# A change to a kernel

A Trainium2 kernel in raw Bass. Each change is traced through the code before it is run; then its result is given, and at the end why.

## The inputs

From the reference program:

~~~python
D_MODEL = 1024
BATCH = 1
SEQ = 1024
DEPTH = 1
CHUNK = 64
BLOCK_Q = 128
N_BRANCH = 4
HEAD_DIM = 64
BRANCH_HEADS = 4
BRANCH_WIDTH = BRANCH_HEADS * HEAD_DIM
LRU_WIDTH = BRANCH_WIDTH
LRU_BLOCKS = BRANCH_HEADS
LRU_BLOCK = LRU_WIDTH // LRU_BLOCKS
LRU_C = 8.0
CONV_W = 4
SB_HEADS = BRANCH_HEADS
SB_WIDTH = BRANCH_WIDTH
GDN_HEADS = BRANCH_HEADS
GDN_WIDTH = BRANCH_WIDTH
RW_HEADS = BRANCH_HEADS
RW_WIDTH = BRANCH_WIDTH
W_LORA = 32
A_LORA = 32
G_LORA = 64
RW_LN_EPS = 64e-5
FFN_DIM = 2816
FFN_CONV_W = 3
EPS = 1e-6
LRU_IN = (LRU_WIDTH, LRU_WIDTH)
SB_IN = (SB_WIDTH, SB_WIDTH, SB_WIDTH)
GDN_IN = (GDN_WIDTH, GDN_WIDTH, GDN_WIDTH, GDN_WIDTH, GDN_HEADS, GDN_HEADS)
RW_IN = (RW_WIDTH, RW_WIDTH, RW_WIDTH, W_LORA, A_LORA, G_LORA)
MIXER_IN = (sum(LRU_IN), sum(SB_IN), sum(GDN_IN), sum(RW_IN))
IN_DIM = sum(MIXER_IN)
kernel_name = "hybrid_gated_parallel_mixer_trunk"
~~~

The reference program's inputs, by name, type and shape:

~~~text
x: float32 [1, 1024, 1024]
c: float32 [1, 1024]
norm1_g: float32 [1, 1024]
norm2_g: float32 [1, 1024]
final_g: float32 [1024]
w_ada: float32 [1, 1024, 6144]
b_ada: float32 [1, 6144]
w_in: float32 [1, 1024, 3208]
lru_conv_w: float32 [1, 4, 256]
lru_conv_b: float32 [1, 256]
lru_w_r: float32 [1, 4, 64, 64]
lru_b_r: float32 [1, 256]
lru_w_i: float32 [1, 4, 64, 64]
lru_b_i: float32 [1, 256]
lru_lambda: float32 [1, 256]
gdn_conv_w: float32 [1, 4, 768]
gdn_a_log: float32 [1, 4]
gdn_dt_bias: float32 [1, 4]
gdn_norm_g: float32 [1, 64]
rw_mu: float32 [1, 896]
rw_w0: float32 [1, 256]
rw_w_up: float32 [1, 32, 256]
rw_a0: float32 [1, 256]
rw_a_up: float32 [1, 32, 256]
rw_g_up: float32 [1, 64, 256]
rw_k_k: float32 [1, 256]
rw_k_a: float32 [1, 256]
rw_r_k: float32 [1, 4, 64]
rw_ln_g: float32 [1, 256]
rw_ln_b: float32 [1, 256]
w_branch: float32 [1, 4, 256, 1024]
w_gate: float32 [1, 4, 1024, 1024]
b_gate: float32 [1, 4, 1024]
w_out: float32 [1, 1024, 1024]
ffn_w_gate: float32 [1, 1024, 2816]
ffn_w_up: float32 [1, 1024, 2816]
ffn_conv_w: float32 [1, 3, 2816]
ffn_w_down: float32 [1, 2816, 1024]
~~~

## The kernel

This version passes the check below. Parts that the changes do not touch are left out, as marked.

~~~python
from contextlib import ExitStack
import numpy as np
import concourse.bass as bass
from concourse import mybir
F32 = mybir.dt.float32
F32R = mybir.dt.float32r
ALU = mybir.AluOpType
ACT = mybir.ActivationFunctionType
P = 128
D = 1024
S = 1024
KT = D // P
HALF = 512
NB = S // P
EPS = 1e-6
RW_LN_EPS = 64e-5
HEAD = 64
# ... lines 18 to 49 left out
for _i in range(NB):
# ... lines 51 to 56 left out
    for _kind, _k in _jobs:
# ... lines 58 to 62 left out
        JOBS[_i].append((_kind, _k, UNIT[_unit], _at))
    _q = _end
assert _q == 4 * NB and U_MIX + len(U_KIND) == U_BR
# ... lines 66 to 99 stand in the diff
                  "d4.0 lo1.3 d4.1 lo4.0 d4.2 lo4.1 d4.3 lo4.2 lo4.3 d3.0 d3.1 d3.2 d3.3 lo3.0 lo3.1 lo3.2 lo3.3 "
                  "e6.0 e6.1 e6.2 e6.3 e7.0 e7.1 e7.2 e7.3 lo6.0 lo6.1 lo6.2 lo6.3 lo7.0 lo7.1 lo7.2 lo7.3"),
    "h2_functions": " ".join(f"hi{_n}.{_j}" for _n in ("11", "21", "12", "22", "1", "4", "3", "6", "7") for _j in range(4)),
}
for _group, _labels in NORM2.items():
    EVENTS[_group] = sorted({_l.split(".")[0] for _l in _labels.split()})
    ORDER[_group] = [(_l.split(".")[0], int(_l.split(".")[1])) for _l in _labels.split()]
# ... lines 107 to 119 left out
MSK_TILES = len(MASKS) + len(CHUNK_MASKS) * CHUNK // P
# ... lines 121 to 135 left out
def program(nc, a, out):
    ctx = ExitStack()
    with ctx:
# ... lines 139 to 145 stand in the diff
            if name not in sems:
                sems[name] = ctx.enter_context(nc.semaphore(name))
            return sems[name]
        def done(label, i):
            group = group_of[label]
            assert (label, i) == ORDER[group][emitted[group]], (label, i, ORDER[group][emitted[group]])
            emitted[group] += 1
            return sem(label)
        def at(label, i, nth=None):
            places = [n for n, e in enumerate(ORDER[group_of[label]]) if e == (label, i)]
            return places[-1 if nth is None else nth - 1] + 1
# ... lines 157 to 183 left out
        eps = sb("eps", [P, 2])
# ... lines 185 to 196 left out
        mbank = ctx.enter_context(nc.psum_tensor("mbank", [P, 4, HALF], F32))
        gb = [gbank[:, i, :] for i in range(4)]
        mb = [mbank[:, i, :] for i in range(4)]
        p_scr = nc.dram_tensor("p_scr", (P_TILES, P, S), F32, kind="Internal").ap()
        def m_(name):
            return msk[:, M[name], :]
        def pc(name, j=0):
            b = PAR[name].start + j
            return par[:, b:b + 1]
        mix_scr = nc.dram_tensor("mix_scr", (KT, P, S), F32, kind="Internal").ap()
# ... lines 207 to 219 left out
        rw, gd = {}, {}
# ... lines 221 to 229 left out
        mix = room("mix", S)
# ... lines 231 to 238 left out
        uw, u_all = room("uw", 512), room("u", 512)
# ... lines 240 to 245 left out
        O_COLS = (NB - 1) * P
        o_room = [r_.rearrange("p (t c) -> p t c", t=2) for r_ in (flat[:, 0:2 * O_COLS], flat[:, 2 * S:2 * S + 2 * O_COLS])]
        GATE_TILE = 8
        def t2(ap):
            return ap.rearrange("p (t c) -> p t c", c=P)
        def t4(ap):
            return ap.rearrange("p (t c) -> p t c", c=P)
        def t64(ap):
            return ap.rearrange("p (h c) -> p h c", c=CHUNK)
        def cm(name):
            return msk[:].rearrange("p m c -> p (m c)")[:, CM[name]:CM[name] + CHUNK]
        def over4(name):
            return cm(name).rearrange("p (h c) -> p h c", h=1).to_broadcast([P, 4, CHUNK])
# ... lines 259 to 274 left out
        late = over("late", [P, 6, HALF], F32, msk_end - 4 * P * (MSK_TILES - 1))
# ... lines 276 to 305 left out
        def std_weight(n):
            up, gate = raw_in if n & 2 else raw0
# ... lines 308 to 317 left out
        def _(sp):
# ... lines 319 to 382 left out
            def gz_in(i):
# ... lines 384 to 391 stand in the diff
            gz_in(0)
            for n in range(2):
                gate_unit("mix", 0, n)
            for i in range(NB):
                for g in range(UNIT[("mix", i, 1)] + 1 - U_MIX, UNIT[("mix", i + 1, 0)] - U_MIX if i < NB - 1 else len(U_KIND)):
                    gate_unit(*U_KIND[g])
                if i < NB - 1:
                    sp.wait_ge(sem("pblk_read"), i + 1)
                    block_in(i + 1)
                    for n in range(2):
                        gate_unit("mix", i + 1, n)
                    block_out(i)
# ... lines 404 to 410 stand in the diff
            o_in(1)
# ... lines 412 to 418 left out
                    sp.wait_ge(sem("gated"), 4 * NB)
                gate_in(s_ // 2, s_)
            sp.dma_start(fa[:, 4:7, :], mix_scr[4:7].rearrange("t p c -> p t c")).then_inc(sem("mix_in1"), 16)
            sp.wait_ge(sem("o_lo"), 2)
# ... lines 423 to 562 left out
        def _(pe):
# ... lines 564 to 676 left out
                                        fa[:, beta_tile(n), k * P:(k + 1) * P], m_("ident"))
# ... lines 678 to 702 left out
            def gates(i, upto):
                while at_mm[i] < upto:
                    kind, k, u, end = next(job for job in JOBS[i] if job[3] > at_mm[i])
                    n, hf = divmod(k, 2)
                    length = 24 if kind == "raw" else 30
                    q = at_mm[i] - (end - length)
                    if q == 0 and hf == 0:
                        pe.wait_ge(sem("w_split"), u + 1)
                    if q < 24:
                        if q == 0:
                            pe.wait_ge(sem(f"gb{2 * hf}_read"), u)
                        step = min(upto - at_mm[i], 24 - q)
                        mm = gemm(2 * hf, u % 2, hf, h_hi, h_lo, KT, q, q + step)
                        if q + step == 24:
                            mm.then_inc(sem(f"gb{2 * hf}_full"), 1)
                    else:
                        if q == 24 and i * 4 + k == 0:
                            for nm, c_ in (("lru_hi", 2), ("lru_lo", 2), ("sb_hi", 8), ("sb_lo", 8)):
                                pe.wait_ge(sem(nm), c_)
                        elif q == 24:
                            pe.wait_ge(sem("gated"), i * 4 + k)
                        step = min(upto - at_mm[i], 30 - q)
                        mm = gemm(1, u % 2, hf, ra[:, 4 * n:4 * n + 2], ra[:, 4 * n + 2:4 * n + 4], 2, q - 24,
                                  q - 24 + step, KT * P)
                        if q + step == 30:
                            mm.then_inc(sem("gb1_full"), 1)
                    at_mm[i] += step
# ... lines 730 to 779 left out
            def gd_sums(i):
                pe.wait_ge(sem("gd_bb"), at("gd_bb", i))
                pe.wait_ge(sem("gd_ln"), at("gd_ln", i))
# ... lines 783 to 786 left out
                last.then_inc(done("gd_g2", i), 1)
            key_norm(0)
            gates(0, FILL_PRE[2])
            gd_norm(0)
# ... lines 791 to 796 stand in the diff
                chunks = (slice(0, 64), slice(64, 128))
                def heads(bank, lhs, rhs, signal=None, off=0, first=None):
                    for h in range(4):
                        hc = slice(h * 64, h * 64 + 64)
                        for c in chunks:
                            mm = pe.matmul(mb[bank][c, off + h * 64:off + h * 64 + 64], lhs[c, hc],
                                           m_("ident")[c, c] if rhs is None else rhs[c, hc],
                                           start=True if first is None else first and h == 0, stop=True,
# ... lines 805 to 832 stand in the diff
                pe.wait_ge(sem("rw_tl"), at("rw_tl", i))
# ... lines 834 to 842 stand in the diff
                    for c, other in zip(chunks, chunks[::-1]):
                        last = pe.matmul(mb[2 + h % 2][other, 256 + t * 64:320 + t * 64], rw["bm"][r:r + 64, t * P + c.start:t * P + c.stop],
                                         ar_i[r:r + 64, t * 256 + c.start:t * 256 + c.stop], start=True, stop=True)
                last.then_inc(done("rw_p7", i), 1)
                pe.wait_ge(sem("rw_akt"), at("rw_akt", i, 2))
                for h in range(4):
                    r, t = 64 * (h % 2), h // 2
                    for c, other in zip(chunks, chunks[::-1]):
# ... lines 851 to 882 stand in the diff
                    o_, r_ = bank[dst, hc], rhs[src, hc]
# ... lines 884 to 889 left out
                    pe.wait_ge(sem("gd_T"), at("gd_T", i, lv + 1))
# ... lines 891 to 933 left out
                        pe.wait_ge(sem("gd_S"), at("gd_S", i, 4))
                    elif i:
                        pe.wait_ge(sem("gd_S"), at("gd_S", i - 1))
# ... lines 937 to 939 left out
                        pe.wait_ge(sem("uw"), at("uw", i))
# ... lines 941 to 986 left out
                gates(i, FILL_STATE[3])
                to_state(1)
# ... lines 989 to 1003 stand in the diff
            def branch_product(t):
# ... lines 1005 to 1010 left out
                    pe.wait_ge(sem("o_lo"), 3 + br)
                else:
                    pe.wait_ge(sem("gated"), 4 * NB + t - 1)
# ... lines 1014 to 1023 left out
                    pe.wait_ge(sem("rw_rno"), at("rw_rno", NB - 1))
                    pe.wait_ge(sem("rw_o"), at("rw_o", NB - 1))
# ... lines 1026 to 1038 left out
            pe.wait_ge(sem("gated"), 6 * NB - 1)
# ... lines 1040 to 1044 left out
            pe.wait_ge(sem("gated"), 6 * NB)
# ... lines 1046 to 1099 left out
            def std_half(hf):
                nm = ("11", "21") if hf == 0 else ("12", "22")
                for k in range(KT):
                    label = "lo" + nm[k // 4]
# ... lines 1104 to 1221 left out
        def _(act):
# ... lines 1223 to 1239 left out
            for hf in range(2):
                act.activation(fa[:, 9, hf * HALF:(hf + 1) * HALF], mb[hf], ACT.Ln, bias=eps[:, 0:1],
                               scale=1.0 / D).then_inc(sem("ln2"), 1)
# ... lines 1243 to 1256 left out
            def lru_gates(c):
# ... lines 1258 to 1260 left out
                act.activation(fa[:, 13, :], mbank[:, 0:2, :].rearrange("p b s -> p (b s)"), ACT.Sigmoid,
                               bias=pc("lru_br", c)).then_inc(sem("lru_gates"), 1)
                act.activation(fa[:, 14, :], mbank[:, 2:4, :].rearrange("p b s -> p (b s)"), ACT.Sigmoid,
                               bias=pc("lru_bi", c)).then_inc(sem("lru_gates"), 1)
# ... lines 1265 to 1442 left out
                act.wait_ge(sem("rw_p2"), at("rw_p2", i))
# ... lines 1444 to 1446 left out
            def prep_gd_root(i):
                act.wait_ge(sem("gd_g1"), at("gd_g1", i))
                act.activation(gd["rn"], gb[3], ACT.Ln, bias=eps[:, 0:1]).then_inc(done("gd_ln", i), 1)
                act.wait_ge(sem("gd_ln"), at("gd_ln", i))
                act.activation(gd["rn"], gd["rn"], ACT.Exp, scale=-0.5).then_inc(done("gd_rn", i), 1)
            def prep_gd_decay(i):
                act.wait_ge(sem("gd_dtm"), at("gd_dtm", i))
                act.activation(gd["dt"], gd["dt"], ACT.Exp).then_inc(done("gd_dt", i), 1)
            prep_decay(0)
            prep_norms(0)
            gate_raw(2)
# ... lines 1458 to 1463 stand in the diff
                f_state = FILL_OF[i][3]
                mixes = [n for n, job in enumerate(JOBS[i]) if job[0] == "mix"]
                raws = [(job[1], job[3]) for job in JOBS[i][mixes[-1] + 1:]]
                def raw_gates(lo, hi):
                    for q, end in raws:
                        if lo < end <= hi:
                            gate_raw(q)
                def gate_sig(job):
                    n, hf = divmod(job, 2)
                    act.wait_ge(sem(f"gb{2 * hf}_full"), UNIT[("mix", i, n)] + 1)
                    if i * 4 + job:
                        act.wait_ge(sem("gated"), i * 4 + job)
                    act.activation(sig, gb[2 * hf], ACT.Sigmoid, bias=pc("b_gate", 8 * n + i)).then_inc(sem(f"gb{2 * hf}_read"), 1)
# ... lines 1477 to 1496 stand in the diff
                act.wait_ge(sem("r3"), at("r3", i))
                act.activation(uw.rearrange("p (c n) -> p c n", c=2), mbank[:, 0::3, 0:256], ACT.Copy).then_inc(done("uw", i), 1)
                if not FULL[i]:
                    gate_sig(3)
# ... lines 1501 to 1504 left out
                else:
                    act.wait_ge(sem("gb1_full"), 4 * NB)
                    for n in range(2):
                        act.wait_ge(sem(f"o_in{n}"), 16)
                        act.activation(ra[:, 4 * n:4 * n + 2, 0:O_COLS], o_room[n], ACT.Copy).then_inc(sem("o_hi"), 1)
# ... lines 1510 to 1538 stand in the diff
                gate = fa[:, GATE_TILE + t % 4, :]
                act.activation(gate, gate, ACT.Sigmoid).then_inc(sem("gate_set"), 1)
            for t in range(4):
                raw_gate(t)
            for k in range(KT):
                act.wait_ge(sem("mixed"), 2 * k + 2)
                act.activation(h_hi[:, k, :], fa[:, k, :], ACT.Copy).then_inc(sem("mixed_hi"), 1)
# ... lines 1546 to 1735 left out
            def group(i, off, last=False):
# ... lines 1737 to 1810 left out
        def _(dve):
# ... lines 1812 to 1896 left out
            def gdn_conv(u):
# ... lines 1898 to 1903 left out
                for j in range(1, 4):
                    dve.wait_ge(sem("conv_tap"), 3 * t + j)
                    ins = dve.scalar_tensor_tensor(f_[:, j:], e_[:, 0:S - j], pc("gdn_cw", t * 4 + 3 - j), f_[:, j:],
# ... lines 1907 to 1915 left out
            for c in range(2):
# ... lines 1917 to 1926 left out
                for t in range(1, 4):
                    dve.wait_ge(chain, n)
                    ins = dve.scalar_tensor_tensor(u_[:, t:], x_[:, 0:S - t], pc("lru_cw", c * 4 + 3 - t), u_[:, t:],
# ... lines 1930 to 2022 left out
            def did(ins):
                ins.then_inc(ch, 1)
                st["n"] += 1
                return st["n"]
            def after(k):
                if k > st["seen"]:
                    dve.wait_ge(ch, k)
                    st["seen"] = k
            r_, k_, v_ = rw["r"], rw["k"], rw["v"]
# ... lines 2032 to 2038 stand in the diff
                return tk[:, k, 4 * i:4 * i + 4].rearrange("p (h o) -> p h o", o=1).to_broadcast([P, 4, w])
            def prep_keys(i):
                dve.wait_ge(sem("pblk_in"), i * 16 + 16)
                dve.tensor_tensor(t2(rw["kkr"]), t2(k_), over_t(PAR["rw_kk"].start, 2), ALU.mult).then_inc(done("rw_kkr", i), 1)
                for t in range(2):
                    c = slice(t * P, (t + 1) * P)
                    dve.tensor_tensor_scan(rw["gs"][:, c], m_("reset"), rw["sw"][:, c], 0.0, ALU.mult, ALU.add).then_inc(done("rw_gs", i), 1)
# ... lines 2046 to 2074 left out
            def prep_gd(i):
                dve.wait_ge(sem("gd_rn"), at("gd_rn", i))
                dve.tensor_tensor(gd["kn"], gd["acc"][:, 256:512], gd["rn"][:, 256:512], ALU.mult).then_inc(done("gd_kn", i), 1)
                dve.scalar_tensor_tensor(kbq[:, :, 1, :], t2(gd["acc"][:, 0:256]), HEAD ** -0.5, t2(gd["rn"][:, 0:256]),
                                         ALU.mult, ALU.mult).then_inc(done("gd_kq", i), 1)
                dve.wait_ge(sem("gd_g2"), at("gd_g2", i))
# ... lines 2081 to 2086 stand in the diff
            prep_decayed(0)
            prep_tails(0)
            prep_gd(0)
            for i in range(NB):
                ahead = i < NB - 1
                def gated(job):
                    n, hf = divmod(job, 2)
                    dve.wait_ge(sem(f"gb{2 * hf}_read"), UNIT[("mix", i, n)] + 1)
                    dve.wait_ge(sem("gb1_full"), i * 4 + job + 1)
# ... lines 2096 to 2102 stand in the diff
                        after(k)
                        dve.tensor_tensor(m_half, m_half, sig, ALU.add).then_inc(sem("gated"), 1)
                def first_blocks(nm, b_, turned, signal, add):
                    T, TT = b_["T"], b_["TT"]
                    if nm == "gd":
                        did(dve.tensor_tensor(t64(TT), t64(b_["ltr"]), over4("lv1T"), ALU.mult))
                    dve.wait_ge(sem(signal), at(signal, i))
                    if nm == "rw":
                        k1 = did(dve.tensor_tensor(eo(T), turned, eo_mask("lv1"), ALU.mult))
                    else:
                        k1 = did(dve.tensor_tensor(t64(T), turned, over4("lv1"), ALU.mult))
                    after(k1)
                    k2 = did(dve.tensor_tensor(t64(TT), over4("ident"), t64(TT), ALU.add if nm == "rw" else ALU.subtract))
# ... lines 2116 to 2149 stand in the diff
                    dve.wait_ge(sem("inv_Y"), at("inv_Y", i, lv + 1))
                    for nm, b_, bank in (("rw", rw, 0), ("gd", gd, 3)):
                        dve.tensor_tensor(t64(b_["Y"]), t64(mb[bank][:, 0:256]), over4(f"lv{size}"), ALU.mult).then_inc(done(f"{nm}_Ym", i), 1)
                    if lv == 1:
                        if i == 0:
                            gated(0)
                        elif not LATE_MIX[i]:
                            gated(1)
                    if lv == 2 and i and LATE_MIX[i]:
                        gated(1)
# ... lines 2160 to 2166 stand in the diff
                    if lv == 4 and ahead:
                        prep_key_scale(i + 1)
                    if lv < 4:
                        dve.wait_ge(sem("inv_Z"), at("inv_Z", i, lv + 1))
                        for nm, b_, bank in (("rw", rw, mb[1]), ("gd", gd, gb[3])):
                            T = halves(b_["T"], size, 0)
                            dve.tensor_tensor(T, T, halves(bank[:, 0:256], size, 0), ALU.subtract).then_inc(done(f"{nm}_T", i), 1)
# ... lines 2174 to 2179 left out
                    dve.wait_ge(sem("ws"), at("ws", i, par_ + 1))
# ... lines 2181 to 2192 left out
                def o_lo(n, nth, cols, o_):
# ... lines 2194 to 2200 stand in the diff
                else:
                    o_lo(0, 1, slice(0, O_COLS), o_room[0])
# ... lines 2203 to 2209 left out
                if not FULL[i]:
                    gated(3)
# ... lines 2212 to 2241 stand in the diff
            def gate_times_branch(t):
                dve.wait_ge(sem("gate_set"), t + 1)
                dve.wait_ge(sem("br_full"), t + 1)
                dve.tensor_tensor(fa[:, GATE_TILE + t % 4, :], fa[:, GATE_TILE + t % 4, :],
                                  gbank[:, 2 * (t % 2):2 * (t % 2) + 2, :].rearrange("p b s -> p (b s)"), ALU.mult).then_inc(sem("gated"), 1)
# ... lines 2247 to 2250 left out
                dve.wait_ge(sem("gated"), 4 * NB + t + 1)
# ... lines 2252 to 2493 left out
            def last_tile(t, made):
                cw = kept(1)
                def half_conv(hf, tap):
# ... lines 2497 to 2499 left out
                    ins = dve.scalar_tensor_tensor(C[:, a_:b_], G[:, a_ - tap:b_ - tap], cw[2 - tap], C[:, a_:b_], ALU.mult, ALU.add)
# ... lines 2501 to 2525 left out
            def group(i, off, last=False):
# ... lines 2527 to 2637 left out
def host_layout(x):
# ... lines 2639 to 2650 left out
    lru, sbw, gdn, rw = w[:, :512], w[:, 512:1280], w[:, 1280:2312], w[:, 2312:]
# ... lines 2652 to 2660 left out
    gate, up = tiles(x["ffn_w_gate"][0]), tiles(x["ffn_w_up"][0])
# ... lines 2662 to 2697 left out
~~~

## The check

Each version is built for the chip and then run in the instruction-level simulator with its race detector on. The run must end, and the outputs must be finite and agree with the reference within bounds. A version can fail by a data race, a semaphore race, a deadlock, NaN or inf, wrong values, a read of memory that it has not written, or a refusal by the build. The simulator fills memory that was never written with NaN and refuses most reads of bytes that still belong to an earlier tile. The race detector takes semaphore waits and drains, with what follows from them, as order. Queue order serves between TensorE's matmuls and transposes, except in the row-tile case below; on another engine it does not order a compute instruction's write after an earlier compute instruction's read, whatever the distance. It also counts as data races, when nothing orders them, two engines on one PSUM bank and 32-partition quadrant, reads included; two matmuls from different row tiles of one tiling mode into one bank and quadrant; and two Pool instructions in which different Q7 cores both read or both write the same 16 partitions, the cores being counted from each operand's start partition. A wait on an engine's compute instruction covers its earlier compute instructions. Most reads of SBUF or PSUM bytes last written under another tensor's name are refused, padding included.

## Change 1, to the kernel above

~~~diff
--- before.py
+++ after.py
@@ -66,34 +66,38 @@
 FULL = [RAW_PER_BLOCK[_i] == 4 for _i in range(NB)]
 LATE_MIX = [JOBS[_i][0][0] == "raw" for _i in range(NB)]
 FILL_TAIL, FILL_PRE = (6, 12, 18, 24), (48, 64, 76, 92, 110)
-FILL = {False: ((10, 22, 36, 41, 48), (58, 68, 78, 88, 96), 104, (114, 120, 130, 140, 156, 174, 192)),
-        True: ((12, 26, 42, 50, 58), (72, 86, 100, 113, 123), 130, (138, 144, 153, 160, 173, 183, 192)),
-        "first": ((120, 134, 150, 158, 166), (180, 194, 208, 222, 236), 248, (258, 264, 274, 284, 300, 318, 336)),
-        "full": ((10, 22, 38, 43, 50), (64, 78, 92, 106, 116), 122, (130, 140, 152, 168, 184, 200, 216))}
-FILL_OF = [FILL["first" if _i == 0 else "full" if FULL[_i] else LATE_MIX[_i]] for _i in range(NB)]
+FILL = {False: ((20, 44, 62), (73, 83, 93, 103, 113), 124, (136, 146, 158, 170, 192)),
+        True: ((20, 44, 62), (74, 86, 96, 108, 118), 128, (138, 146, 156, 168, 192)),
+        "first": ((130, 152, 170), (182, 194, 208, 222, 236), 248, (258, 268, 282, 298, 336)),
+        "full": ((20, 44, 62), (74, 84, 96, 108, 120), 132, (144, 154, 168, 184, 216)),
+        "last": ((20, 44, 62), (74, 84, 96, 108, 118), 124, (134, 142, 154, 170, 184, 200, 216))}
+FILL_OF = [FILL["first" if _i == 0 else "last" if _i == NB - 1 else "full" if FULL[_i] else LATE_MIX[_i]] for _i in range(NB)]
 E_HALF = float(np.exp(-0.5))
 _INV_P = ["inv_Y", "inv_Z", "inv_ZT"]
 _INV_T = ["rw_Ym", "gd_Ym", "rw_T", "gd_T", "rw_TT", "gd_TT"]
 _SUM = ["rw_s", "gd_s", "rw_Yd", "gd_Yd"]
 EVENTS = {
-    "products": (["rw_p4", "rw_p6", "rw_p5", "rw_p7", "rw_p8", "rw_p3", "rw_r1", "gd_g3", "gd_g4", "gd_g5", "gd_g6"]
+    "products": (["-rw_m1", "-gd_m", "rw_p6", "rw_p5", "rw_p4", "gd_g3", "rw_p7", "rw_p8", "rw_p3", "gd_g5", "-rw_m2", "rw_r1", "gd_g4", "gd_g6"]
                  + _INV_P * 4 + ["inv_Y", "inv_ZT", "r3"]
-                 + ["ws"] + _SUM + ["+rw_p2", "ws", "+gd_g1"] + _SUM + ["+gd_g2", "rw_m1", "gd_m", "rw_m2"]),
-    "functions": (["rw_tokVA", "rw_tokBK", "rw_x", "gd_eg", "uw"]
+                 + ["ws"] + _SUM + ["+rw_p2", "ws", "+gd_g1"] + _SUM + ["+gd_g2"]),
+    "functions": (["rw_tokBK", "rw_tokVA", "-gd_lno", "-gd_rno", "-rw_y2", "gd_eg", "-rw_lno", "-rw_rno", "rw_x", "uw"]
                   + ["+rw_sq", "+rw_ex", "+rw_ex", "+rw_ex", "+rw_dec", "+gd_sq", "+gd_bb", "+rw_ln", "+rw_rn"]
-                  + ["+gd_ln", "+gd_rn", "rw_y", "gd_y2", "+gd_dt", "gd_lno", "gd_rno", "rw_y2", "rw_lno", "rw_rno"]),
-    "values": (["rw_akt", "rw_akt", "rw_ltr", "rw_ltr", "rw_ltr", "rw_bon", "rw_T", "gd_kb", "gd_tok", "gd_tok", "gd_ltr", "gd_qkt", "gd_T"]
+                  + ["+gd_ln", "+gd_rn", "rw_y", "gd_y2", "+gd_dt"]),
+    "values": (["-rw_yc", "rw_akt", "rw_akt", "gd_kb", "-gd_o", "rw_ltr", "rw_ltr", "rw_ltr", "gd_ltr", "gd_qkt", "rw_T", "-rw_o", "rw_bon",
+                "gd_tok", "gd_tok", "gd_T"]
                + _INV_T * 2 + _INV_T[:2] + ["+rw_kkr", "+rw_gs", "+rw_gs"] + _INV_T[2:] + _INV_T
                + ["rw_Ym", "gd_Ym", "+rw_gm", "+rw_k2", "rw_TT", "gd_TT"]
                + ["new_u", "+rw_bonp"] + ["rw_S"] * 4 + ["gd_S"] * 4
                + ["+rw_ar", "+rw_ar", "+rw_km", "new_u", "+rw_bm", "+rw_tl", "+rw_tl"] + ["rw_S"] * 4 + ["gd_S"] * 4
-               + ["+gd_kn", "+gd_kq", "+gd_dtm", "rw_yc", "gd_o", "rw_o"]),
+               + ["gd_oz", "+gd_kn", "+gd_kq", "+gd_dtm"]),
 }
 ORDER = {}
 for _group, _labels in EVENTS.items():
     ORDER[_group] = [(_l[1:], 0) for _l in _labels if _l[0] == "+"]
     for _i in range(NB):
-        ORDER[_group] += [(_l[1:], _i + 1) if _l[0] == "+" else (_l, _i) for _l in _labels if _l[0] != "+" or _i < NB - 1]
+        _shift = {"+": 1, "-": -1}
+        ORDER[_group] += [(_l.lstrip("+-"), _i + _shift.get(_l[0], 0)) for _l in _labels if 0 <= _i + _shift.get(_l[0], 0) < NB]
+    ORDER[_group] += [(_l[1:], NB - 1) for _l in _labels if _l[0] == "-"]
 NORM2 = {
     "h2_values": ("t11.0 t11.1 lo11.0 t11.2 lo11.1 t11.3 lo11.2 t21.0 lo11.3 t21.1 lo21.0 t21.2 lo21.1 t21.3 lo21.2 t12.0 lo21.3 t12.1 lo12.0 "
                   "t12.2 lo12.1 t12.3 lo12.2 t22.0 lo12.3 t22.1 lo22.0 t22.2 lo22.1 t22.3 lo22.2 e1.0 lo22.3 e1.1 lo1.0 e1.2 lo1.1 e1.3 lo1.2 "
@@ -139,7 +143,7 @@
         def sb(name, shape, dt=F32):
             return ctx.enter_context(nc.sbuf_tensor(name, shape, dt))
         sems = {}
-        group_of = {label.lstrip("+"): group for group, labels in EVENTS.items() for label in labels}
+        group_of = {label.lstrip("+-"): group for group, labels in EVENTS.items() for label in labels}
         emitted = {group: 0 for group in EVENTS}
         def sem(name):
             name = group_of.get(name, name)
@@ -384,8 +388,8 @@
                 sp.dma_start(gz.rearrange("p (t c) -> p t c", c=P), p_scr[P_EARLY:, :, i * P:(i + 1) * P].rearrange("t p c -> p t c")).then_inc(sem("gz_in"), 16)
             def block_out(i):
                 sp.wait_ge(sem("gated"), i * 4 + 4)
+                sp.dma_start(mix_scr[i], mix).then_inc(sem("mix_stored"), 16)
                 sp.wait_ge(sem("rw_o"), at("rw_o", i))
-                sp.dma_start(mix_scr[i], mix).then_inc(sem("block_stored"), 16)
                 for o_, t in ((rw["o"], 2), (gd["o"], 0)):
                     sp.dma_start(o_scr[t:t + 2, :, i * P:(i + 1) * P].rearrange("t p c -> p t c"), t2(o_)).then_inc(sem("block_stored"), 16)
             block_in(0)
@@ -404,7 +408,8 @@
                     gz_in(i + 1)
             def o_in(n):
                 sp.dma_start(o_room[n], o_scr[2 * n:2 * n + 2, :, 0:O_COLS].rearrange("t p c -> p t c")).then_inc(sem(f"o_in{n}"), 16)
-            sp.wait_ge(sem("block_stored"), 48 * (NB - 1))
+            sp.wait_ge(sem("mix_stored"), 16 * (NB - 1))
+            sp.wait_ge(sem("block_stored"), 32 * (NB - 1))
             sp.wait_ge(sem("pblk_read"), NB)
             o_in(0)
             sp.wait_ge(sem("rw_p3"), at("rw_p3", NB - 1))
@@ -791,6 +796,15 @@
             gates(0, FILL_PRE[3])
             gd_sums(0)
             gates(0, FILL_PRE[4])
+            def output_sums(i):
+                pe.wait_ge(sem("rw_y"), at("rw_y", i))
+                pe.wait_ge(sem("gd_S"), at("gd_S", i, 8))
+                pe.matmul(mb[0][:, 256:512], m_("bd"), rw["y"], start=True, stop=True).then_inc(done("rw_m1", i), 1)
+                pe.wait_ge(sem("gd_y2"), at("gd_y2", i))
+                pe.matmul(mb[1][:, 256:512], m_("bd"), gd["y2"], start=True, stop=True).then_inc(done("gd_m", i), 1)
+            def output_squares(i):
+                pe.wait_ge(sem("rw_y2"), at("rw_y2", i))
+                pe.matmul(gb[3][:, 256:512], m_("bd"), rw["y2"], start=True, stop=True).then_inc(done("rw_m2", i), 1)
             for i in range(NB):
                 ar_i = ars[i % 2]
                 FILL_S1, FILL_INV, FILL_LAST, FILL_STATE = FILL_OF[i]
@@ -805,28 +819,19 @@
                                            skip_group_check=first is not None)
                     if signal:
                         mm.then_inc(done(signal, i), 1)
-                def scores(b0, key, both, signal):
+                def scores(b0, key, both, signal, off=0):
                     for h in range(4):
                         r, t = 64 * (h % 2), h // 2
                         for c in chunks:
-                            out_ = mb[b0 + h % 2][c, 0:256].rearrange("p (w t n) -> p w t n", w=2, t=2)[:, :, t, :]
+                            out_ = mb[b0 + h % 2][c, off:off + 256].rearrange("p (w t n) -> p w t n", w=2, t=2)[:, :, t, :]
                             rhs = both[r:r + 64, t * 256:(t + 1) * 256].rearrange("p (w n) -> p w n", w=2)[:, :, c]
                             last = pe.matmul(out_, key[r:r + 64, t * P + c.start:t * P + c.stop], rhs, start=True, stop=True)
                     if signal:
                         last.then_inc(done(signal, i), 1)
                 if i:
-                    pe.wait_ge(sem("gd_o"), at("gd_o", i - 1))
+                    output_sums(i - 1)
                 else:
                     pe.wait_ge(sem("ab_read"), 1)
-                pe.wait_ge(sem("rw_ar"), at("rw_ar", i, 2))
-                for t in range(2):
-                    pe.transpose(mb[3][:, t * P:(t + 1) * P], rw["v"][:, t * P:(t + 1) * P], m_("ident"))
-                for t in range(2):
-                    last = pe.transpose(mb[3][:, (2 + t) * P:(3 + t) * P], ar_i[:, t * 256:t * 256 + P], m_("ident"))
-                last.then_inc(done("rw_p4", i), 1)
-                if i:
-                    pe.wait_ge(sem("rw_lno"), at("rw_lno", i - 1))
-                else:
                     pe.wait_ge(sem("tk_act"), 3)
                 pe.wait_ge(sem("rw_km"), at("rw_km", i))
                 scores(0, rw["km"], ar_i, "rw_p6")
@@ -834,9 +839,23 @@
                 for t in range(4):
                     last = pe.transpose(mb[2][:, t * P:(t + 1) * P], (rw["bt"] if t < 2 else rw["kt"])[:, (t % 2) * P:(t % 2 + 1) * P], m_("ident"))
                 last.then_inc(done("rw_p5", i), 1)
+                if i:
+                    pe.wait_ge(sem("gd_oz"), at("gd_oz", i - 1))
+                pe.wait_ge(sem("rw_ar"), at("rw_ar", i, 2))
+                for t in range(2):
+                    pe.transpose(mb[3][:, t * P:(t + 1) * P], rw["v"][:, t * P:(t + 1) * P], m_("ident"))
+                for t in range(2):
+                    last = pe.transpose(mb[3][:, (2 + t) * P:(3 + t) * P], ar_i[:, t * 256:t * 256 + P], m_("ident"))
+                last.then_inc(done("rw_p4", i), 1)
+                pe.wait_ge(sem("gd_dtm"), at("gd_dtm", i))
+                for t in range(4):
+                    last = pe.matmul(gb[3][:, t * P:(t + 1) * P], gd["bb"][:, t * P:(t + 1) * P],
+                                     m_("tri" if t < 2 else "ident"), start=True, stop=True)
+                last.then_inc(done("gd_g3", i), 1)
                 gates(i, FILL_S1[0])
                 pe.wait_ge(sem("rw_bm"), at("rw_bm", i))
                 pe.wait_ge(sem("rw_tokBK"), at("rw_tokBK", i))
+                pe.wait_ge(sem("rw_tokVA"), at("rw_tokVA", i))
                 scores(2, rw["bm"], ar_i, None)
                 for h in range(4):
                     r, t = 64 * (h % 2), h // 2
@@ -851,32 +870,30 @@
                         last = pe.matmul(mb[h % 2][other, t * 64:t * 64 + 64], ar_i[r:r + 64, t * 256 + c.start:t * 256 + c.stop],
                                          rw["bm"][r:r + 64, t * P + c.start:t * P + c.stop], start=True, stop=True)
                 last.then_inc(done("rw_p8", i), 1)
-                pe.wait_ge(sem("gd_dtm"), at("gd_dtm", i))
+                pe.wait_ge(sem("gd_eg"), at("gd_eg", i))
+                pe.wait_ge(sem("gd_kb"), at("gd_kb", i))
                 pe.wait_ge(sem("rw_bonp"), at("rw_bonp", i))
                 pe.matmul(gb[3][:, 0:256], m_("bd"), rw["bonp"], start=True, stop=True).then_inc(done("rw_p3", i), 1)
+                if i:
+                    pe.wait_ge(sem("rw_yc"), at("rw_yc", i - 1))
+                    pe.wait_ge(sem("gd_lno"), at("gd_lno", i - 1))
+                scores(0, gd["kn"], gd["kbq"], "gd_g5", 256)
+                if i:
+                    output_squares(i - 1)
                 gates(i, FILL_S1[1])
                 pe.wait_ge(sem("rw_ltr"), at("rw_ltr", i, 3))
                 heads(3, rw["akt"], rw["tokVA"], "rw_r1")
-                pe.wait_ge(sem("rw_bon"), at("rw_bon", i))
-                for t in range(4):
-                    last = pe.matmul(gb[3][:, t * P:(t + 1) * P], gd["bb"][:, t * P:(t + 1) * P],
-                                     m_("tri" if t < 2 else "ident"), start=True, stop=True)
-                last.then_inc(done("gd_g3", i), 1)
-                pe.wait_ge(sem("gd_kn"), at("gd_kn", i))
+                pe.wait_ge(sem("gd_qkt"), at("gd_qkt", i))
                 pe.wait_ge(sem("rw_T"), at("rw_T", i, 1))
                 for t in range(2):
                     pe.transpose(mb[1][:, t * P:(t + 1) * P], gd["kn"][:, t * P:(t + 1) * P], m_("ident"))
                 for t in range(2):
                     last = pe.transpose(mb[1][:, (2 + t) * P:(3 + t) * P], gd["acc"][:, (4 + t) * P:(5 + t) * P], m_("ident"))
                 last.then_inc(done("gd_g4", i), 1)
+                pe.wait_ge(sem("gd_ltr"), at("gd_ltr", i))
+                heads(2, gd["ltr"], None, "gd_g6")
                 gates(i, FILL_S1[2])
                 pe.wait_ge(sem("rw_x"), at("rw_x", i))
-                pe.wait_ge(sem("gd_kb"), at("gd_kb", i))
-                scores(2, gd["kn"], gd["kbq"], "gd_g5")
-                gates(i, FILL_S1[3])
-                pe.wait_ge(sem("gd_ltr"), at("gd_ltr", i))
-                heads(1, gd["ltr"], None, "gd_g6")
-                gates(i, FILL_S1[4])
                 c0, c1 = chunks
                 def inv_product(bank, lhs, rhs, h, src, dst, s_=None, upper=0):
                     hc = slice(h * 64, h * 64 + 64)
@@ -989,15 +1006,10 @@
                 if i < NB - 1:
                     gd_sums(i + 1)
                 gates(i, FILL_STATE[4])
-                pe.wait_ge(sem("rw_y"), at("rw_y", i))
-                pe.wait_ge(sem("gd_S"), at("gd_S", i, 8))
-                pe.matmul(mb[0][:, 0:256], m_("bd"), rw["y"], start=True, stop=True).then_inc(done("rw_m1", i), 1)
-                pe.wait_ge(sem("gd_y2"), at("gd_y2", i))
-                pe.matmul(mb[1][:, 0:256], m_("bd"), gd["y2"], start=True, stop=True).then_inc(done("gd_m", i), 1)
-                gates(i, FILL_STATE[5])
-                pe.wait_ge(sem("rw_y2"), at("rw_y2", i))
-                pe.matmul(mb[0][:, 256:512], m_("bd"), rw["y2"], start=True, stop=True).then_inc(done("rw_m2", i), 1)
-                gates(i, FILL_STATE[6])
+            output_sums(NB - 1)
+            gates(NB - 1, FILL_STATE[5])
+            output_squares(NB - 1)
+            gates(NB - 1, FILL_STATE[6])
             pe.wait_ge(sem("gated"), 4 * NB)
             for hf in range(2):
                 pe.wait_ge(sem(f"gb{2 * hf}_read"), U_BR)
@@ -1458,6 +1470,19 @@
             prep_gd_root(0)
             prep_gd_decay(0)
             gate_raw(3)
+            def gd_out_root(i):
+                act.wait_ge(sem("gd_m"), at("gd_m", i))
+                act.activation(gd["rno"], mb[1][:, 256:512], ACT.Ln, bias=eps[:, 0:1], scale=1.0 / HEAD).then_inc(done("gd_lno", i), 1)
+                act.wait_ge(sem("gd_lno"), at("gd_lno", i))
+                act.activation(gd["rno"], gd["rno"], ACT.Exp, scale=-0.5).then_inc(done("gd_rno", i), 1)
+            def rw_out_square(i):
+                act.wait_ge(sem("rw_yc"), at("rw_yc", i))
+                act.activation(rw["y2"], rw["yc"], ACT.Square).then_inc(done("rw_y2", i), 1)
+            def rw_out_root(i):
+                act.wait_ge(sem("rw_m2"), at("rw_m2", i))
+                act.activation(rw["u"], gb[3][:, 256:512], ACT.Ln, bias=eps[:, 1:2], scale=1.0 / HEAD).then_inc(done("rw_lno", i), 1)
+                act.wait_ge(sem("rw_lno"), at("rw_lno", i))
+                act.activation(rw["u"], rw["u"], ACT.Exp, scale=-0.5).then_inc(done("rw_rno", i), 1)
             for i in range(NB):
                 ahead = i < NB - 1
                 late = LATE_MIX[i]
@@ -1477,20 +1502,29 @@
                 def last_o_hi(n, made, o_):
                     act.wait_ge(sem(made), at(made, NB - 1))
                     act.activation(ra[:, 4 * n:4 * n + 2, O_COLS:], t2(o_), ACT.Copy).then_inc(sem("o_hi"), 1)
+                act.wait_ge(sem("rw_p5"), at("rw_p5", i))
+                act.activation(rw["tokBK"], mb[2], ACT.Copy).then_inc(done("rw_tokBK", i), 1)
                 act.wait_ge(sem("rw_p4"), at("rw_p4", i))
                 act.activation(rw["tokVA"], mb[3], ACT.Copy).then_inc(done("rw_tokVA", i), 1)
-                act.wait_ge(sem("rw_p5"), at("rw_p5", i))
-                act.activation(rw["tokBK"], mb[2], ACT.Copy).then_inc(done("rw_tokBK", i), 1)
+                if i:
+                    act.wait_ge(sem("rw_akt"), at("rw_akt", i, 2))
+                    gd_out_root(i - 1)
+                    rw_out_square(i - 1)
+                act.wait_ge(sem("gd_g3"), at("gd_g3", i))
+                act.wait_ge(sem("gd_kb"), at("gd_kb", i))
+                act.activation(gd["eg"], gb[3][:, 0:256], ACT.Exp).then_inc(done("gd_eg", i), 1)
                 if i == 0:
                     gate_raw(4)
-                act.wait_ge(sem("rw_r1"), at("rw_r1", i))
-                act.activation(rw["x"], mb[3][:, 0:256], ACT.Copy).then_inc(done("rw_x", i), 1)
-                act.wait_ge(sem("gd_g3"), at("gd_g3", i))
-                act.activation(gd["eg"], gb[3][:, 0:256], ACT.Exp).then_inc(done("gd_eg", i), 1)
+                else:
+                    rw_out_root(i - 1)
                 act.preload_act_table_set("sigmoid_and_others")
                 if late:
                     gate_raw(JOBS[i][mixes[0] - 1][1])
-                for job in range(4 if FULL[i] else 3):
+                else:
+                    gate_sig(0)
+                act.wait_ge(sem("rw_r1"), at("rw_r1", i))
+                act.activation(rw["x"], mb[3][:, 0:256], ACT.Copy).then_inc(done("rw_x", i), 1)
+                for job in range(0 if late else 1, 4 if FULL[i] else 3):
                     gate_sig(job)
                 if FULL[i]:
                     act.preload_act_table_set("natural_log_exp_and_others")
@@ -1510,29 +1544,21 @@
                 raw_gates(0, f_state[2])
                 if ahead:
                     prep_gd_root(i + 1)
-                raw_gates(f_state[2], f_state[4])
+                raw_gates(f_state[2], f_state[3])
                 act.wait_ge(sem("rw_Yd"), at("rw_Yd", i, 2))
                 act.activation(rw["y"], mb[2][:, 0:256], ACT.Copy).then_inc(done("rw_y", i), 1)
                 act.wait_ge(sem("gd_Yd"), at("gd_Yd", i, 2))
                 act.activation(gd["y2"], mb[3][:, 0:256], ACT.Square).then_inc(done("gd_y2", i), 1)
                 if ahead:
                     prep_gd_decay(i + 1)
-                act.wait_ge(sem("gd_m"), at("gd_m", i))
-                act.activation(gd["rno"], mb[1][:, 0:256], ACT.Ln, bias=eps[:, 0:1], scale=1.0 / HEAD).then_inc(done("gd_lno", i), 1)
-                act.wait_ge(sem("gd_lno"), at("gd_lno", i))
-                act.activation(gd["rno"], gd["rno"], ACT.Exp, scale=-0.5).then_inc(done("gd_rno", i), 1)
-                act.wait_ge(sem("rw_yc"), at("rw_yc", i))
-                act.activation(rw["y2"], rw["yc"], ACT.Square).then_inc(done("rw_y2", i), 1)
-                raw_gates(f_state[4], f_state[5])
-                if not ahead:
-                    last_o_hi(0, "gd_o", gd["o"])
-                act.wait_ge(sem("rw_m2"), at("rw_m2", i))
-                act.activation(rw["u"], mb[0][:, 256:512], ACT.Ln, bias=eps[:, 1:2], scale=1.0 / HEAD).then_inc(done("rw_lno", i), 1)
-                act.wait_ge(sem("rw_lno"), at("rw_lno", i))
-                act.activation(rw["u"], rw["u"], ACT.Exp, scale=-0.5).then_inc(done("rw_rno", i), 1)
-                if not ahead:
-                    last_o_hi(1, "rw_o", rw["o"])
-                raw_gates(f_state[5], f_state[6])
+                raw_gates(f_state[3], f_state[4])
+            gd_out_root(NB - 1)
+            rw_out_square(NB - 1)
+            raw_gates(f_state[4], f_state[5])
+            last_o_hi(0, "gd_o", gd["o"])
+            rw_out_root(NB - 1)
+            last_o_hi(1, "rw_o", rw["o"])
+            raw_gates(f_state[5], f_state[6])
             act.preload_act_table_set("sigmoid_and_others")
             def raw_gate(t):
                 act.wait_ge(sem(f"sig_in{t % 4}"), 16 * (t // 4 + 1))
@@ -2032,7 +2058,7 @@
             kbq = gd["kbq"].rearrange("p (t w c) -> p t w c", t=2, w=2)
             h64 = lambda ap: ap.rearrange("p (h c) -> p h c", c=64)
             c4 = lambda ap: ap.rearrange("p (c s) -> p c s", s=CHUNK)
-            both = lambda b0: mbank[:, b0:b0 + 2, 0:256].rearrange("p b (w t c) -> p b w t c", w=2, t=2)
+            both = lambda b0, off=0: mbank[:, b0:b0 + 2, off:off + 256].rearrange("p b (w t c) -> p b w t c", w=2, t=2)
             eo = lambda ap: ap.rearrange("p (t e c) -> p e t c", t=2, e=2)
             eo_mask = lambda name: cm(name).rearrange("p (e t c) -> p e t c", e=1, t=1).to_broadcast([P, 2, 2, CHUNK])
             def per_head(i, k, w):
@@ -2081,6 +2107,30 @@
                 k = did(dve.tensor_tensor(t64(gd["dt"]), t64(gb[3][:, 0:256]), per_head(i, 2, CHUNK), ALU.subtract))
                 after(k)
                 dve.tensor_tensor(t64(gd["dt"]), t64(gd["dt"]), over4("neg"), ALU.min).then_inc(done("gd_dtm", i), 1)
+            def rw_centre(i):
+                dve.wait_ge(sem("rw_m1"), at("rw_m1", i))
+                dve.scalar_tensor_tensor(rw["yc"], mb[0][:, 256:512], -1.0 / HEAD, rw["y"], ALU.mult, ALU.add).then_inc(done("rw_yc", i), 1)
+            def gd_gated(i):
+                dve.wait_ge(sem("gd_y2"), at("gd_y2", i))
+                dve.wait_ge(sem("gz_in"), i * 16 + 16)
+                if i:
+                    dve.wait_ge(sem("block_stored"), 32 * i)
+                dve.scalar_tensor_tensor(gd["o"], mb[3][:, 0:256], pc("gdn_ng"), gd["z"], ALU.mult, ALU.mult).then_inc(done("gd_oz", i), 1)
+            def gd_output(i):
+                dve.wait_ge(sem("gd_rno"), at("gd_rno", i))
+                dve.wait_ge(sem("gd_oz"), at("gd_oz", i))
+                dve.tensor_tensor(gd["o"], gd["o"], gd["rno"], ALU.mult).then_inc(done("gd_o", i), 1)
+            def rw_output(i):
+                dve.wait_ge(sem("rw_rno"), at("rw_rno", i))
+                k = did(dve.tensor_tensor(rw["yc"], rw["yc"], rw["u"], ALU.mult))
+                after(k)
+                for t in range(2):
+                    c = slice(t * P, (t + 1) * P)
+                    k = did(dve.tensor_scalar(rw["yc"][:, c], rw["yc"][:, c], pc("rw_lng", t), pc("rw_lnb", t), ALU.mult, ALU.add))
+                after(k)
+                k = did(dve.tensor_tensor(rw["yc"], rw["yc"], rw["bon"], ALU.add))
+                after(k)
+                dve.tensor_tensor(rw["o"], rw["yc"], rw["gate"], ALU.mult).then_inc(done("rw_o", i), 1)
             prep_keys(0)
             prep_key_scale(0)
             prep_bonus(0)
@@ -2096,7 +2146,7 @@
                     m_half = mix[:, hf * HALF:(hf + 1) * HALF]
                     if n == 0:
                         if hf == 0 and i:
-                            dve.wait_ge(sem("block_stored"), 48 * i)
+                            dve.wait_ge(sem("mix_stored"), 16 * i)
                         dve.tensor_tensor(m_half, sig, gb[1], ALU.mult).then_inc(sem("gated"), 1)
                     else:
                         k = did(dve.tensor_tensor(sig, sig, gb[1], ALU.mult))
@@ -2116,34 +2166,42 @@
                     after(k2)
                     dve.tensor_tensor(t64(T), over4("ident"), t64(T), add).then_inc(done(f"{nm}_T", i), 1)
                 dve.wait_ge(sem("rw_p6"), at("rw_p6", i))
+                if i:
+                    rw_centre(i - 1)
                 dve.tensor_tensor(eo(rw["akt"]), both(0)[:, :, 0], eo_mask("strict"), ALU.mult).then_inc(done("rw_akt", i), 1)
                 dve.tensor_tensor(eo(rw["rkt"]), both(0)[:, :, 1], eo_mask("tri"), ALU.mult).then_inc(done("rw_akt", i), 1)
+                dve.wait_ge(sem("gd_g3"), at("gd_g3", i))
+                dve.tensor_tensor(kbq[:, :, 0, :], t2(gd["kn"]), t2(gb[3][:, 256:512]), ALU.mult).then_inc(done("gd_kb", i), 1)
+                if i:
+                    gd_output(i - 1)
+                dve.wait_ge(sem("gd_eg"), at("gd_eg", i))
+                did(dve.tensor_tensor(t2(gd["qd"]), kbq[:, :, 1, :], t2(gd["eg"]), ALU.mult))
                 dve.wait_ge(sem("rw_p7"), at("rw_p7", i))
                 dve.tensor_tensor(eo(rw["ltr"]), mbank[:, 2:4, 256:384].rearrange("p b (t c) -> p b t c", t=2), eo_mask("nstrict"),
                                   ALU.mult).then_inc(done("rw_ltr", i), 1)
                 dve.tensor_tensor(eo(rw["TT"]), both(2)[:, :, 0], eo_mask("lv1T"), ALU.mult).then_inc(done("rw_ltr", i), 1)
                 dve.tensor_tensor(eo(rw["rbt"]), both(2)[:, :, 1], eo_mask("tri"), ALU.mult).then_inc(done("rw_ltr", i), 1)
+                dve.wait_ge(sem("gd_g5"), at("gd_g5", i))
+                dve.wait_ge(sem("gd_dt"), at("gd_dt", i))
+                k = did(dve.tensor_tensor(eo(gd["ltr"]), both(0, 256)[:, :, 0], eo(gd["dt"]), ALU.mult))
+                after(k)
+                dve.tensor_tensor(t64(gd["ltr"]), t64(gd["ltr"]), over4("strict"), ALU.mult).then_inc(done("gd_ltr", i), 1)
+                dve.tensor_tensor(eo(gd["qkt"]), both(0, 256)[:, :, 1], eo(gd["dt"]), ALU.mult).then_inc(done("gd_qkt", i), 1)
+                dve.wait_ge(sem("rw_ltr"), at("rw_ltr", i, 2))
+                first_blocks("rw", rw, mbank[:, 0:2, 0:P].rearrange("p b (t c) -> p b t c", t=2), "rw_p8", ALU.add)
+                if i:
+                    rw_output(i - 1)
                 dve.wait_ge(sem("rw_p3"), at("rw_p3", i))
                 dve.tensor_tensor(rw["bon"], gb[3][:, 0:256], v_, ALU.mult).then_inc(done("rw_bon", i), 1)
-                dve.wait_ge(sem("rw_ltr"), at("rw_ltr", i, 2))
-                first_blocks("rw", rw, mbank[:, 0:2, 0:P].rearrange("p b (t c) -> p b t c", t=2), "rw_p8", ALU.add)
-                dve.wait_ge(sem("gd_g3"), at("gd_g3", i))
-                dve.wait_ge(sem("gd_eg"), at("gd_eg", i))
-                dve.tensor_tensor(kbq[:, :, 0, :], t2(gd["kn"]), t2(gb[3][:, 256:512]), ALU.mult).then_inc(done("gd_kb", i), 1)
-                did(dve.tensor_tensor(t2(gd["qd"]), kbq[:, :, 1, :], t2(gd["eg"]), ALU.mult))
+                if i and not LATE_MIX[i]:
+                    gated(0)
                 dve.wait_ge(sem("gd_g4"), at("gd_g4", i))
                 dve.tensor_tensor(h64(gd["vb"]), h64(mb[1][:, 256:512]), per_head(i, 1, 64), ALU.mult).then_inc(done("gd_tok", i), 1)
                 dve.tensor_tensor(h64(gd["kbe"]), h64(mb[1][:, 0:256]), per_head(i, 4, 64), ALU.mult).then_inc(done("gd_tok", i), 1)
                 dve.tensor_tensor(h64(gd["kd"]), h64(mb[1][:, 0:256]), per_head(i, 3, 64), ALU.mult).then_inc(sem("pblk_read"), 1)
-                dve.wait_ge(sem("gd_g5"), at("gd_g5", i))
-                dve.wait_ge(sem("gd_dt"), at("gd_dt", i))
-                k = did(dve.tensor_tensor(eo(gd["ltr"]), both(2)[:, :, 0], eo(gd["dt"]), ALU.mult))
-                after(k)
-                dve.tensor_tensor(t64(gd["ltr"]), t64(gd["ltr"]), over4("strict"), ALU.mult).then_inc(done("gd_ltr", i), 1)
-                dve.tensor_tensor(eo(gd["qkt"]), both(2)[:, :, 1], eo(gd["dt"]), ALU.mult).then_inc(done("gd_qkt", i), 1)
                 dve.wait_ge(sem("gd_qkt"), at("gd_qkt", i))
-                first_blocks("gd", gd, t64(mb[1][:, 0:256]), "gd_g6", ALU.subtract)
-                if i:
+                first_blocks("gd", gd, t64(mb[2][:, 0:256]), "gd_g6", ALU.subtract)
+                if i and LATE_MIX[i]:
                     gated(0)
                 for lv in range(5):
                     size = 2 << lv
@@ -2160,7 +2218,7 @@
                     if lv == 3:
                         if i == 0:
                             gated(1)
-                        elif FULL[i]:
+                        elif not LATE_MIX[i]:
                             gated(2)
                     if lv == 2 and ahead:
                         prep_keys(i + 1)
@@ -2194,7 +2252,10 @@
                     dve.wait_ge(sem("o_hi"), nth)
                     dve.tensor_tensor(ra[:, 4 * n + 2:4 * n + 4, cols], o_, ra[:, 4 * n:4 * n + 2, cols].bitcast(F32),
                                       ALU.subtract).then_inc(sem("o_lo"), 1)
-                gated(3 if FULL[i] else 2)
+                if FULL[i]:
+                    gated(3)
+                elif LATE_MIX[i]:
+                    gated(2)
                 new_values(0)
                 if ahead:
                     prep_bonus(i + 1)
@@ -2212,30 +2273,15 @@
                 if ahead:
                     prep_tails(i + 1)
                 next_state(1)
+                gd_gated(i)
                 if ahead:
                     prep_gd(i + 1)
-                dve.wait_ge(sem("rw_m1"), at("rw_m1", i))
-                dve.scalar_tensor_tensor(rw["yc"], mb[0][:, 0:256], -1.0 / HEAD, rw["y"], ALU.mult, ALU.add).then_inc(done("rw_yc", i), 1)
-                dve.wait_ge(sem("gd_rno"), at("gd_rno", i))
-                k = did(dve.scalar_tensor_tensor(gd["o"], mb[3][:, 0:256], pc("gdn_ng"), gd["rno"], ALU.mult, ALU.mult))
-                after(k)
-                dve.wait_ge(sem("gz_in"), i * 16 + 16)
-                dve.tensor_tensor(gd["o"], gd["o"], gd["z"], ALU.mult).then_inc(done("gd_o", i), 1)
-                if not ahead:
-                    o_lo(0, 3, slice(O_COLS, S), t2(gd["o"]))
-                dve.wait_ge(sem("rw_rno"), at("rw_rno", i))
-                k = did(dve.tensor_tensor(rw["yc"], rw["yc"], rw["u"], ALU.mult))
-                after(k)
-                for t in range(2):
-                    c = slice(t * P, (t + 1) * P)
-                    k = did(dve.tensor_scalar(rw["yc"][:, c], rw["yc"][:, c], pc("rw_lng", t), pc("rw_lnb", t), ALU.mult, ALU.add))
-                after(k)
-                k = did(dve.tensor_tensor(rw["yc"], rw["yc"], rw["bon"], ALU.add))
-                after(k)
-                dve.tensor_tensor(rw["o"], rw["yc"], rw["gate"], ALU.mult).then_inc(done("rw_o", i), 1)
-                if not ahead:
-                    dve.wait_ge(sem("rw_o"), at("rw_o", i))
-                    o_lo(1, 4, slice(O_COLS, S), t2(rw["o"]))
+            rw_centre(NB - 1)
+            gd_output(NB - 1)
+            o_lo(0, 3, slice(O_COLS, S), t2(gd["o"]))
+            rw_output(NB - 1)
+            dve.wait_ge(sem("rw_o"), at("rw_o", NB - 1))
+            o_lo(1, 4, slice(O_COLS, S), t2(rw["o"]))
             def mixed_lo(k):
                 dve.wait_ge(sem("mixed_hi"), k + 1)
                 dve.tensor_tensor(h_lo[:, k, :], fa[:, k, :], h_hi[:, k, :].bitcast(F32), ALU.subtract).then_inc(sem("mixed_lo"), 1)
~~~

### Trace

**Step 1. Hunks in order.**
1. `FILL` tables reshaped, with a "last" entry. `EVENTS` gains "-" labels, meaning block i-1 inside trip i.
2. `group_of` strips "-".
3. SP: the `mix` store moves to the new semaphore `mix_stored`. `block_stored` counts 32 per block.
4. SP end waits: `16*(NB-1)` and `32*(NB-1)`.
5. PE: `output_sums` writes `mb[0]` and `mb[1]` columns 256:512. `output_squares` writes `gb[3][:, 256:512]`.
6. PE reorder: `rw_p6`, `rw_p5`, `rw_p4`, `gd_g3`. `gd_g5` goes to `mb[0:2]` at offset 256, `gd_g6` to `mb[2]`.
7. PE tail after the loop.
8. ACT: output roots move into the next trip, and `rw_x` moves later.
9. DVE: `rw_centre`, `gd_gated` (new label `gd_oz`), `gd_output`, `rw_output`, plus reordered head and `gated` calls.

**Step 2. Event order.** Each group shares one semaphore, so a wait covers earlier events of that engine.
- PE emits m1(i-1), gd_m(i-1), p6, p5, p4, g3, p7, p8, p3, g5, m2(i-1), r1, g4, g6.
- ACT emits tokBK, tokVA, gd_lno, gd_rno, rw_y2, gd_eg, rw_lno, rw_rno, rw_x, uw.
- DVE emits yc, akt×2, kb, gd_o, ltr×3, gd_ltr, qkt, rw_T, rw_o, bon, tok×2, gd_T, and `gd_oz` before `gd_kn`.

All three match `EVENTS`, and so do the tails, so the assert in `done` holds. `FILL_S1` uses indices 0..2 of 3. In-loop `FILL_STATE` uses index 4 of 5, and index 6 is used only with "last", which has 7. The unprinted uses of `FILL_STATE[0..2]` fit the tuple length.

**Step 3. Cycles at the head of trip i.** ACT `gd_out_root` needs `rw_akt`, which needs `rw_p6`. `gd_eg` needs `gd_g3` and `gd_kb`. DVE `gd_output` needs `gd_rno`, which ACT emits before `gd_eg`. PE p3 needs `gd_eg`, and g5 needs `rw_yc` and `gd_lno`, all already reachable. `rw_output(i-1)` needs `rw_rno`, from m2, which PE issues right after g5. The chain runs forward.

Filler gates, with a mix job of 30 matmuls:
- Non-late block: job 0 fills `gb0` at 24 and `gb1` at 30, inside `FILL_S1[1]` = 44. Job 1 reaches q=24 at 54, inside 62, and waits for `gated` i*4+1.
- DVE `gated(0)` follows `rw_bon` and needs ACT `gate_sig(0)`, which follows `rw_out_root`. None of these needs PE beyond 44.
- PE g4 waits for `rw_T`, which precedes `gated(0)`. No cycle forms.

The late-block offsets depend on `JOBS`, which is left out.

**Step 4. Bank `mb[0]`/`mb[1]`.**
- PE m1 and gd_m (columns 256:512) and the p6 scores come from one engine. The tiling modes differ: full array against 64-row tiles.
- DVE `rw_centre(i-1)` reads `mb[0]` only after `dve.wait_ge(sem("rw_p6"), ...)`, so PE has finished there.
- ACT reads `mb[1][:, 256:512]` after `rw_akt` nth 2, so DVE's reads of both banks are complete.
- The next PE write is p8, into `mb[h % 2]`. Its printed wait is `pe.wait_ge(sem("rw_akt"), at("rw_akt", i, 2))`, which covers DVE's `rw_yc` and `akt` reads.

Is ACT's `gd_lno(i-1)` read of `mb[1]` ordered with p8's write to `mb[1]`? That needs the full list of PE waits before p8.

**Step 5. Waits ahead of p8 in trip 1.** The printed PE waits from the head of the trip are:
- `rw_y(0)`, `gd_S(0,8)`, `gd_y2(0)`
- `rw_km`, `rw_tl`, `gd_oz(0)`, `rw_ar`, `gd_dtm`
- the gate waits
- `rw_bm`, `rw_tokBK(1)`, `rw_tokVA(1)`, `rw_akt(1,2)`

The latest ACT event among the "functions" waits is `rw_tokVA(1)`, which ACT emits before `gd_lno(0)`. The gate wait within `gates(1, 20)` is `gb2_read >= u`. That count belongs to an earlier unit's read. In ACT's order, trip 1 makes no gate read before `gd_out_root(0)`, since `gate_raw` and `gate_sig` come after `rw_out_root`. A gate wait covering `gd_lno(0)` would need `gd_eg`, then `rw_m2`, which PE issues later, so it cannot be such a wait.

Through DVE, `rw_akt(1,2)` precedes `gd_output(0)`, the first DVE wait on `gd_rno`. The wait `pe.wait_ge(sem("gd_lno"), at("gd_lno", i - 1))` stands after p3, in front of g5, which is too late for p8.

In the other direction, ACT's waits before the Ln are `rw_p5`, `rw_p4`, `rw_akt(1,2)` and `gd_m(0)`. The latest PE event is `rw_p4`, or `rw_p6` through DVE. All come before `rw_p8`.

So both engines are released by the same event, `rw_akt(1,2)`:
- PE writes `mb[1][other, t*64:t*64+64]` for h = 1, 3, with `other` taking both 64:128 and 0:64, which is all four quadrants.
- ACT reads `mb[1][:, 256:512]`, also all four quadrants.

The columns are disjoint. The Trainium skill, "PSUM — Partial Sum Buffer", states that two different engines on one bank and quadrant collide even at disjoint columns, and the check counts this as a data race. The pair is unordered in trips 1 through 7. Trip 0 skips it through `if i:`. The lines between the `rw_akt` wait and the p8 matmul are all printed or stand in the diff context, and they hold only the two loops.

**Step 6. The same ACT read against DVE.** DVE's next `mb[1]` reads are `both(0, 256)` after `gd_g5`, and g5 waits for `gd_lno`. That side is closed by the PE wait.

**Step 7. Bank `gb[3]`.**
- g3 follows `gd_dtm(i)`, which covers the `gd_g2` read.
- DVE reads kb, then ACT reads eg after `gd_kb`. p3 waits for both.
- m2 follows on PE. ACT `rw_lno(i-1)` reads after m2.
- DVE `rw_bon` reads after `rw_output(i-1)`, which waited for `rw_rno`.
- The wait for `rw_p3` alone would leave m2 open against `rw_bon`, but `rw_rno` follows m2, which closes it for i ≥ 1. At i = 0 there is no m2.
- `inv_Z` writes `gb[3]` after `gd_T`, which follows `rw_bon`.

**Step 8. `mb[2]` and `mb[3]`.**
- p5 follows `rw_y(i-1)` and `gd_S`. p4 follows `gd_oz(i-1)` and `gd_y2(i-1)`.
- `gd_gated` reads `mb[3]` after `gd_y2`, so ACT and DVE are apart.
- p7 waits for both tok copies.
- g6 into `mb[2]` follows `rw_ltr` nth 3 and `gd_ltr`.

These orders are explicit.

**Step 9. DMA counts.** `block_out` runs for i = 0..6, giving `mix_stored` 112 and `block_stored` 224, equal to the end waits. `gd_gated(i)` waits for 32·i, after `rw_o(i-1)` in DVE order, so SP can supply it. The next stores need `rw_o(i)`, later than that wait. Line 383, the wait in `gz_in`, is left out. So are the aliases of `rw["bon"]`, `rw["gate"]` and `rw["u"]`, and whether they survive into the next trip is not judged here.

**Step 10. Weighing.** The build asserts hold, and no printed wait cycle was found. The p8 write against the `gd_lno` read on `mb[1]` lacks an ordering on every schedule and is first met in trip 1. Faults behind unprinted lines are only possible. The forecast is a data race, in the form of a PSUM bank conflict.

Verdict before the run: it fails with a data race (chance of passing: 6 in 100).

### Result

The version failed with a data race.

~~~text
PsumBankConflict: PSUM bank conflict (core 0): PE WRITE(mbank) and the earlier Activation READ(mbank) both use PSUM bank 5, partitions 64-95, and nothing orders them: the earlier instruction is Activation instruction #335 and engine PE is only synchronized with Activation instructions through #334.
Prior Instruction I-11679 : ACT Activation wait:S[products]>=44 out=[dt.float32@fa_set+18944:[[20480, 128], [1, 256]]] in=[dt.float32@mbank_set+768:[[2048, 128], [1, 256]], dt.float32@eps_set:[[2, 128], [1, 1]], 0.015625, 0] func=ActivationFunctionType.Ln  update:S[functions]++1
Current Instruction I-4516 :  PE Matmult out=[dt.float32@mbank_set+131584:[[2048, 64], [1, 64]]] in=[dt.float32@fa_set+1315328:[[20480, 64], [1, 64]], dt.float32@fa_set+1324032:[[20480, 64], [1, 64]]] start_tensor_calc=True stop_tensor_calc=True tile_size=(64, 64) tile_position=(64, 64) 
~~~

## Trying a fix

Step 5 found it. ACT instruction #335 is the `gd_lno` Ln at mbank+768, bank 5; PE is covered only through #334. The write at +131584 is `rw_p8`'s first `mb[1]` block, partitions 64-127. PE needs `gd_lno(i - 1)` before `rw_p8`, not merely before `gd_g5`.

~~~diff
--- before.py
+++ after.py
@@ -865,4 +865,6 @@
                 last.then_inc(done("rw_p7", i), 1)
                 pe.wait_ge(sem("rw_akt"), at("rw_akt", i, 2))
+                if i:
+                    pe.wait_ge(sem("gd_lno"), at("gd_lno", i - 1))
                 for h in range(4):
                     r, t = 64 * (h % 2), h // 2
~~~

The wait covers the Ln's read before any `rw_p8` block is written. It cannot close a cycle: that Ln needs `gd_m(i - 1)`, `rw_p4(i)` and `rw_akt(i, 2)`, none of which needs `rw_p8`. No count changes. The other printed bank handovers recount as ordered. The risk is a hidden second fault in left-out aliases, fill positions or the wait at line 383, now that outputs live into the next trip. Chance of passing: 70 in 100.

The patched version passed the check.

The run confirms that the added wait closes the fault; the patched version was not run on a chip. It cures it and gives up only the overlap of `rw_p8` with the Ln. The later `gd_lno` wait ahead of `gd_g5` is now redundant. The forecast's "wait at line 383" is false: that line is `def gz_in(i):`. Its fill positions and aliases were doubts about left-out lines, and the patch rests on none.

## Why change 1 failed

The rule comes from the check and the Trainium skill, "PSUM — Partial Sum Buffer": two engines on one bank and quadrant collide even at disjoint columns. By that page, an overlap on a chip raises `PSUM_COLLISION` and corrupts reads. In the original kernel, TensorE's wait on `rw_lno(i - 1)`, which follows `gd_lno`, protected these matmuls.

The trace in hindsight. Step 5 decided it, and its finding holds. One statement of step 9 is false: line 383 is the printed `def gz_in(i):`, and the body of `gz_in` is the single `sp.dma_start(gz...` line in the diff's context, so it holds no wait and none is left out. The order comes from its caller: `gz_in(i + 1)` follows `block_out(i)`, which waits for `rw_o(i)`, after DVE's read of `gd["z"]` in `gd_gated(i)`. The verdict does not rest on it.

Some steps rested on left-out lines: step 2 on the uses of `FILL_STATE[0..2]`, steps 3 and 5 on `JOBS`, step 7 on the `inv_Z` product, and step 9 on the aliases of `rw["bon"]`, `rw["gate"]` and `rw["u"]`. The patched version alters none of these, so those doubts close in the simulator, not on a chip. The trace named no second fault.

To carry over. When a PSUM read is deferred into the next trip, list every access of that trip by another engine to the same bank and quadrant, at any columns. Each one must be ordered before the read or after it. Here a wait that covers the read must stand before the first matmul that is not ordered before the read, not only before the one that reuses its columns.
